# Two-layer trunk with Hyena, SSD, latent and windowed attention mixers, and FFN

A Trainium2 kernel in Tile, and a series of changes to it. Each change is traced through the code, then its result is given.

For each of two layers, `mixers` computes four branches (latent attention, Hyena convolution, sliding-window attention, SSD) and leaves them in the DRAM tiles `yd`, after which `out_proj` and `rest` follow. Precision is kept by splitting float32 operands into a high and a low `F32R` part and summing several matmuls in PSUM. Branches and projections are Python generators, and `interleave` decides the order in which their instructions are traced by stepping the flow with the smallest ratio of steps taken to its number. Semaphores are generated from that traced order, so a read is ordered after a write only if the write was traced first. Tiles come from pools with a fixed number of slots per tag: `"wraw"` and `"whl"` for weights, `"ps"` and `"pp"` for PSUM, `"X"` for large activations.

## The inputs

The reference program's inputs, by name, type and shape:

~~~text
x: float32 [1, 1024, 1024]
p: float32 [2, 1, 1024, 256]
emb_ln_g: float32 [1024]
emb_ln_b: float32 [1024]
w_in: float32 [2, 1024, 2728]
mla_q_norm: float32 [2, 256]
mla_kv_norm: float32 [2, 128]
mla_w_uq: float32 [2, 256, 384]
mla_w_ukv: float32 [2, 128, 512]
hy_conv_w: float32 [2, 3, 768]
hy_conv_b: float32 [2, 768]
hy_f_w1: float32 [2, 33, 64]
hy_f_b1: float32 [2, 64]
hy_f_freq: float32 [2, 64]
hy_f_w2: float32 [2, 64, 64]
hy_f_b2: float32 [2, 64]
hy_f_w3: float32 [2, 64, 1024]
hy_bias: float32 [2, 2, 256]
swa_sink: float32 [2, 4]
ssd_conv_w: float32 [2, 3, 768]
ssd_conv_b: float32 [2, 768]
ssd_dt_bias: float32 [2, 2, 4]
ssd_a_log: float32 [2, 2, 4]
ssd_d: float32 [2, 2, 4]
mix_norm_g: float32 [2, 1024]
w_out: float32 [2, 1024, 1024]
ln1_g: float32 [2, 1024]
ln1_b: float32 [2, 1024]
ffn_w_gate: float32 [2, 1024, 2816]
ffn_w_up: float32 [2, 1024, 2816]
ffn_conv_w: float32 [2, 3, 2816]
ffn_conv_b: float32 [2, 2816]
ffn_w_down: float32 [2, 2816, 1024]
ln2_g: float32 [2, 1024]
ln2_b: float32 [2, 1024]
ple_w_proj: float32 [2, 256, 1024]
ple_w_gate: float32 [2, 1024, 1024]
ple_b_gate: float32 [2, 1024]
ln3_g: float32 [2, 1024]
ln3_b: float32 [2, 1024]
~~~

## The kernel

This version passes the check below. Parts that the changes do not touch are left out, as marked.

~~~python
import math
from contextlib import ExitStack, contextmanager
import numpy as np
import concourse.bass as bass
import concourse.tile as tile
from concourse import mybir
from concourse._compat import with_exitstack
F32 = mybir.dt.float32
F32R = mybir.dt.float32r
AF = mybir.ActivationFunctionType
ALU = mybir.AluOpType
AX = mybir.AxisListType
PSUM = bass.MemoryType.PSUM
DRAM = bass.MemoryType.DRAM
RIGHT = "right"
L, T, D, FF = 2, 1024, 1024, 2816
NF = FF // 128
ALPHA = (2.0 * L) ** 0.25
LN_EPS, RMS_EPS = 1e-5, 1e-6
SQ2 = math.sqrt(2.0)
GAMMA = {1: 0.0, 2: SQ2, 3: -SQ2}
CHUNKS = ((0, 2), (2, 4), (4, 7), (7, 10), (10, 13), (13, 16), (16, 19), (19, 22))
C_HYC, C_SSDC, C_FFC, C_GQ, C_GKV, C_MIX, C_D, C_MLP, C_SINK, C_DTB, C_ALOG = (
    0, 24, 48, 136, 138, 139, 147, 151, 154, 158, 166)
NPP = 174
T_CQ, T_CKV, T_HY, T_SQ, T_SK, T_SV, T_Z, T_X, T_B, T_C = 0, 2, 3, 9, 11, 12, 13, 15, 17, 19
NT_IN = 21
def r(ap):
    return ap.bitcast(F32)
def interleave(*flows):
    live = [[g, 0, n] for g, n in flows]
    while live:
        f = min(live, key=lambda f: f[1] / f[2])
        try:
            next(f[0])
            f[1] += 1
        except StopIteration:
            live.remove(f)
def run(flow):
    for _ in flow:
        pass
class Trunk:
    def __init__(self, ctx, tc, t):
        self.ctx, self.tc, self.nc, self.t = ctx, tc, tc.nc, t
    def pool(self, st, name, bufs=1, **kw):
        return st.enter_context(self.tc.tile_pool(name=name, bufs=bufs, **({} if "space" in kw else {"reuse_waits": "tile"}), **kw))
    @contextmanager
    def in_order(self, *engines):
        traced = self.nc.cur_bb.bb.instructions
        last = traced[-1]
        yield
        start = next(k for k in reversed(range(len(traced))) if traced[k] is last) + 1
        prev = {}
        for i in traced[start:]:
            if i.engine in engines:
                if i.engine in prev:
                    self.tc.add_manual_dep(i, prev[i.engine], mybir.DependencyInfo(
                        mybir.DependencyClass.NoSync, mybir.DependencyReason.DATA), reason="in_order")
                prev[i.engine] = i.name
    def act(self, out, in_, func=AF.Copy, **kw):
        self.nc.scalar.activation(out, in_, func, **kw)
    def tt(self, out, a, b, op, eng=None):
        (eng or self.nc.vector).tensor_tensor(out, a, b, op=op)
    def stt(self, out, a, s, b, op0, op1):
        self.nc.vector.scalar_tensor_tensor(out, a, s, b, op0=op0, op1=op1)
    def split(self, hi, lo, src, eng=None):
        self.act(hi, src)
        self.tt(lo, src, r(hi), ALU.subtract, eng)
    def mm(self, out, terms):
        n = len(terms)
        for i, (a, b) in enumerate(terms):
            ins = self.nc.tensor.matmul(out, a, b, start=i == 0, stop=i == n - 1)
        return ins.ins
    @staticmethod
    def p3(ahi, alo, bhi, blo):
        return [(ahi, bhi), (ahi, blo), (alo, bhi)]
    def one(self, dt=F32):
        return self.ps1.tile([128, 512], dt, name="ps", tag="ps")
    def two(self):
        return self.ps2.tile([128, 1024], F32, name="pp", tag="pp")
    def load_w(self, src, shape, pool=None, tag="whl", eng=None, bufs=None):
        nc = self.nc
        raw = self.wp.tile(shape, F32, name="wraw", tag="wraw", bufs=2)
        nc.sync.dma_start(raw, src)
        pool = pool or self.wp
        kw = {"bufs": 4} if pool is self.wp else {"bufs": bufs} if bufs else {}
        hi = pool.tile(shape, F32R, name="wh", tag=tag, **kw)
        lo = pool.tile(shape, F32R, name="wl", tag=tag, **kw)
        self.split(hi, lo, raw, eng or nc.gpsimd)
        return hi, lo
    def new_x(self):
        ts = [[[self.xp.tile([128, 4, 512], F32R, name="x", tag="X") for _ in range(2)] for _ in range(2)] for _ in range(2)]
        return tuple([[ts[hf][kg][i] for hf in range(2)] for kg in range(2)] for i in range(2))
    @staticmethod
    def xcol(x, k, c0, n):
        return x[k // 4][c0 // 512][:, k % 4, c0 % 512:c0 % 512 + n]
# ... lines 97 to 109 left out
    def to_x_after(self, x, H, t0, t1, ins, pair=False):
        with self.tc.issue_after(ins):
            for i in range(t0, t1):
                self.to_x(x, H[i], i, pair)
    def load_ln(self, pool, g, b):
        gt = pool.tile([128, D], F32, name="lng", tag="lng")
        bt = pool.tile([128, D], F32, name="lnb", tag="lnb")
# ... lines 117 to 119 left out
    def layer_norm(self, h, gb, eps=None, first=None):
        nc = self.nc
        st = first or self.ln_half(h, 0)
        self.ln_half(h, 1, st)
        mv = self.sm.tile([128, 2], F32, name="mv")
        nc.vector.bn_aggr(mv, st)
        nb = self.sm.tile([128, 1], F32, name="nb")
        nc.vector.tensor_scalar(nb, mv[:, 0:1], -1.0, None, op0=ALU.mult)
        rs = self.sm.tile([128, 1], F32, name="rs")
# ... lines 129 to 131 left out
        def scale():
            self.act(h, h, AF.Identity, scale=rs, bias=nb)
# ... lines 134 to 139 left out
    def ln_half(self, h, i, st=None):
        if st is None:
            st = self.sm.tile([128, 2, 6], F32, name="st")
        self.nc.vector.bn_stats(st[:, i, :], h[:, i * 512:(i + 1) * 512])
        return st
    def constants(self):
        nc, t = self.nc, self.t
        cp = self.pool(self.ctx, "cst")
        self.ident = cp.tile([128, 128], F32, name="ident")
        nc.sync.dma_start(self.ident, t["c_ident"])
        self.tri = cp.tile([128, 2, 128], F32, name="tri")
        nc.sync.dma_start(self.tri, t["c_tri"])
        one = cp.tile([128, 1], F32, name="ones")
        nc.vector.memset(one, 1.0)
        self.ones = one.to_broadcast([128, 128])
        self.rope = cp.tile([128, 2, 8, 2, 16], F32, name="rope")
        nc.sync.dma_start(self.rope, t["c_rope"])
        self.eps_ln = cp.tile([128, 1], F32, name="eps_ln")
        nc.vector.memset(self.eps_ln, LN_EPS)
        self.eps_ln1 = cp.tile([128, 1], F32, name="eps_ln1")
        nc.vector.memset(self.eps_ln1, LN_EPS / ALPHA ** 2)
        self.zero = cp.tile([128, 1], F32, name="zero")
        nc.vector.memset(self.zero, 0.0)
        self.mhalf = cp.tile([128, 1], F32, name="mhalf")
        nc.vector.memset(self.mhalf, -0.5)
        self.pp = []
        for l in range(L):
            p = cp.tile([128, NPP], F32, name=f"pp{l}")
            nc.sync.dma_start(p, t["pp"][l])
            self.pp.append(p)
    def build(self):
        tc, ctx = self.tc, self.ctx
# ... lines 172 to 178 left out
        self.khat = [[self.dram.tile([128, 3 if q == 0 else 2, 512], F32, name=f"khat{l}_{q}")
                      for q in range(8)] for l in range(L)]
        x = None
        for l in range(L):
            with ExitStack() as st:
# ... lines 184 to 187 left out
                else:
                    x, late = nxt
                rows = self.mixers(l, x, mu, late, st)
                hst = ExitStack()
                H, lp, x, ins = self.out_proj(l, hst, *rows)
            nxt = self.rest(l, hst, H, lp, x, ins)
    def embed(self, mu):
        self.hres = self.dram.tile([T, D], F32, name="hres0")
        x = self.new_x()
        with ExitStack() as st:
            hp = self.pool(st, "hp0", 3)
            gb = self.load_ln(hp, self.t["emb_ln_g"], self.t["emb_ln_b"])
            for tt in range(8):
                h = hp.tile([128, D], F32, name="h", tag="h")
# ... lines 202 to 211 left out
    def sin_of(self, fp, out, pre):
        nc = self.nc
        k = fp.tile([64, T], F32, name="k")
# ... lines 215 to 219 left out
        for c in (c1, c2, c3):
            self.stt(pre, k, -c, pre, ALU.mult, ALU.add)
        nc.vector.tensor_scalar(pre, pre, 3.1415925, -3.1415925, op0=ALU.min, op1=ALU.max)
        self.act(out, pre, AF.Sin)
    def filters(self, l):
        nc, t, pp = self.nc, self.t, self.pp[l]
        with ExitStack() as st:
            f1 = self.pool(st, f"f1_{l}")
            s = f1.tile([128, T], F32R, name="s")
            sr = f1.tile([128, T], F32R, name="sr")
            w3h = f1.tile([128, T], F32R, name="w3h")
            w3l = f1.tile([128, T], F32R, name="w3l")
            with ExitStack() as s0:
                f0 = self.pool(s0, f"f0_{l}")
                feat = f0.tile([33, T], F32, name="feat")
                nc.sync.dma_start(feat, t["c_feat"])
                w1 = f0.tile([33, 64], F32, name="w1")
                nc.sync.dma_start(w1, t["hy_f_w1"][l])
                w2 = f0.tile([64, 64], F32, name="w2")
                nc.sync.dma_start(w2, t["hy_f_w2"][l])
                w3 = f0.tile([128, T], F32, name="w3")
# ... lines 241 to 244 left out
                for i, w in enumerate((w1, w2)):
                    pre = f0.tile([64, T], F32, name="pre")
# ... lines 247 to 251 left out
                    hn = f0.tile([64, T], F32, name=f"hn{i}")
# ... lines 253 to 263 left out
            fk = self.pool(st, f"fk_{l}")
            fl = lambda a: a.rearrange("p a c -> p (a c)")
            for n in range(2):
                cn = slice(n * 256, (n + 1) * 256)
                bias = f2.tile([1, 256], F32, name="bias")
                nc.sync.dma_start(bias, t["hy_bias"][l, :, cn])
                km = fk.tile([128, 8, 256], F32, name="km")
                kp = fk.tile([128, 8, 256], F32, name="kp")
                for tt in range(8):
                    cs = slice(tt * 128, (tt + 1) * 128)
                    dec = f2.tile([128, 2, 256], F32, name="dec")
                    nc.sync.dma_start(dec, t["c_decay"][tt])
                    hk = f2.tile([128, 2, 256], F32, name="hk")
# ... lines 277 to 287 left out
                for q, hi, lo in self.bruun(f2, fl(km), fl(kp), 256):
                    fm = self.load_f(f2, "c_fwd", q)
                    kt = f2.tile([128, 2, 256], F32, name="kt")
                    ps = self.one()
                    for j in range(2):
                        self.mm(ps[:, j * 256:(j + 1) * 256], [x for k in range(2) for x in self.p3(
                            fm[0][:, k, j * 128:(j + 1) * 128], fm[1][:, k, j * 128:(j + 1) * 128],
                            hi[:, k * 256:(k + 1) * 256], lo[:, k * 256:(k + 1) * 256])])
                    self.act(kt, ps.rearrange("p (j c) -> p j c", j=2))
                    if q == 0:
                        k2 = f2.tile([128, 256], F32, name="k2", bufs=1)
# ... lines 299 to 304 left out
    def load_f(self, pool, name, q):
        m = pool.tile([128, 2, 2, 256], F32R, name=name, tag=name)
        self.nc.gpsimd.dma_start(m, self.t[name][q])
        return m[:, 0], m[:, 1]
    def bruun(self, pool, zm, zp, C):
        nc = self.nc
        def B(a, i, n):
            return a[:, i * C:(i + n) * C]
        for kind in range(4):
            w = pool.tile([128, 4 * C], F32, name="l1", tag="l1")
            if kind < 2:
                self.tt(w, B(zm, 0, 4), B(zm, 4, 4), ALU.subtract if kind else ALU.add, nc.gpsimd if kind else nc.vector)
            else:
                sg = SQ2 if kind == 2 else -SQ2
                if kind == 2:
                    t0 = pool.tile([128, 2 * C], F32, name="t0", tag="l1a", bufs=1)
                    t1 = pool.tile([128, 2 * C], F32, name="t1", tag="l1b", bufs=1)
                    self.tt(t0, B(zp, 0, 2), B(zp, 4, 2), ALU.subtract, nc.gpsimd)
                    self.tt(t1, B(zp, 2, 2), B(zp, 6, 2), ALU.add)
                self.stt(B(w, 0, 2), B(zp, 6, 2), sg, t0, ALU.mult, ALU.add)
                self.stt(B(w, 2, 2), B(zp, 4, 2), -sg, t1, ALU.mult, ALU.add)
            if kind:
                bt = math.sqrt(2.0 - GAMMA[kind])
                u0 = pool.tile([128, 2 * C], F32, name="u0", tag="l2t", bufs=1)
                self.tt(B(u0, 0, 1), B(w, 0, 1), B(w, 2, 1), ALU.subtract)
                self.stt(B(u0, 1, 1), B(w, 3, 1), 1.0 - GAMMA[kind], B(w, 1, 1), ALU.mult, ALU.add)
            for s in range(2):
                v = pool.tile([128, 2 * C], F32, name="v", tag="l2")
                if kind == 0:
                    self.tt(v, B(w, 0, 2), B(w, 2, 2), ALU.subtract if s else ALU.add)
                else:
                    b = -bt if s else bt
                    self.stt(B(v, 0, 1), B(w, 3, 1), b, B(u0, 0, 1), ALU.mult, ALU.add)
                    self.stt(B(v, 1, 1), B(w, 2, 1), -b, B(u0, 1, 1), ALU.mult, ALU.add)
                hi = pool.tile([128, 2 * C], F32R, name="rh", tag="rh")
                lo = pool.tile([128, 2 * C], F32R, name="rl", tag="rl")
                self.split(hi, lo, v, nc.vector if s else nc.gpsimd)
                yield 2 * kind + s, hi, lo
    def conv_fft(self, l, n, pool, z, feature_major, out):
        nc = self.nc
        cn = slice(n * 256, (n + 1) * 256)
        def B(a, i, k):
            return a[:, :, i * 128:(i + k) * 128] if feature_major else a[:, i * 256:(i + k) * 256]
        def new(nb, name, **kw):
            if feature_major:
                return pool.tile([128, 2, nb * 128], F32, name=name, **kw)
            return pool.tile([128, nb * 256], F32, name=name, **kw)
        def spectrum(q, hi, lo):
            fm = self.load_f(pool, "c_fwd", q)
            kt = pool.tile([128, 2, 256], F32, name="kt")
            nc.sync.dma_start(kt, self.khat[l][q][:, 0:2, cn])
            zs = self.one()
            for j in range(2):
                self.mm(zs[:, j * 256:(j + 1) * 256], [x for k in range(2) for x in self.p3(
                    fm[0][:, k, j * 128:(j + 1) * 128], fm[1][:, k, j * 128:(j + 1) * 128],
                    hi[:, k * 256:(k + 1) * 256], lo[:, k * 256:(k + 1) * 256])])
            zv = zs.rearrange("p (j c) -> p j c", j=2)
            a = pool.tile([128, 2, 256], F32, name="pa")
            b = pool.tile([128, 2, 256], F32, name="pb", bufs=1)
            if q == 0:
                k2 = pool.tile([128, 256], F32, name="k2", bufs=1)
                nc.sync.dma_start(k2, self.khat[l][q][:, 2, cn])
                self.tt(a[:, 0, :], zv[:, 0, :], kt[:, 0, :], ALU.mult)
                self.tt(a[:, 1, :], zv[:, 1, :], k2, ALU.mult)
            else:
                self.tt(a, zv, kt[:, 0:1, :].to_broadcast([128, 2, 256]), ALU.mult)
            self.tt(b, zv, kt[:, 1:2, :].to_broadcast([128, 2, 256]), ALU.mult)
            self.tt(a[:, 0, :], a[:, 0, :], b[:, 1, :], ALU.subtract)
            self.tt(a[:, 1, :], a[:, 1, :], b[:, 0, :], ALU.add)
            ph = pool.tile([128, 2, 256], F32R, name="ph")
            pl = pool.tile([128, 2, 256], F32R, name="pl")
            self.split(ph, pl, a)
            return q, ph, pl
        polys = []
        st = {}
        def inverse(q, ph, pl):
            gm = self.load_f(pool, "c_inv", q)
            os = self.one()
            for j in range(2):
                cs = slice(j * 128, (j + 1) * 128)
                if feature_major:
                    terms = [x for k in range(2) for x in self.p3(ph[:, k, cs], pl[:, k, cs], gm[0][:, k, :], gm[1][:, k, :])]
                else:
                    terms = [x for k in range(2) for x in self.p3(gm[0][:, k, cs], gm[1][:, k, cs], ph[:, k, :], pl[:, k, :])]
                self.mm(os[:, j * 256:(j + 1) * 256], terms)
            ov = os.rearrange("p (c x) -> p c x", c=2) if feature_major else os
            if q % 2 == 0:
                st["first"] = new(2, "first", bufs=1)
                self.act(st["first"], ov)
                return
            first = st["first"]
            kind = q // 2
            w = new(4, "w", bufs=2)
            if kind == 0:
                self.tt(B(w, 0, 2), first, ov, ALU.add)
                self.tt(B(w, 2, 2), first, ov, ALU.subtract)
            else:
                bt = math.sqrt(2.0 - GAMMA[kind])
                s = new(2, "si", bufs=1)
                self.tt(s, first, ov, ALU.add)
                d = first
                self.tt(d, first, ov, ALU.subtract)
                self.stt(B(w, 0, 1), B(d, 1, 1), -1.0 / bt, B(s, 0, 1), ALU.mult, ALU.add)
                self.stt(B(w, 1, 1), B(d, 0, 1), -(1.0 - GAMMA[kind]) / bt, B(s, 1, 1), ALU.mult, ALU.add)
                self.act(B(w, 2, 1), B(d, 1, 1), scale=-1.0 / bt)
                self.act(B(w, 3, 1), B(d, 0, 1), scale=1.0 / bt)
            polys.append(w)
            if kind == 1:
                p, qq = polys
                ym = st["ym"] = new(8, "ym", bufs=1)
                self.tt(B(ym, 0, 4), p, qq, ALU.add, nc.gpsimd)
                self.tt(B(ym, 4, 4), p, qq, ALU.subtract, nc.gpsimd)
            elif kind == 2:
                self.tt(B(st["ym"], 0, 4), B(st["ym"], 0, 4), w, ALU.add, nc.gpsimd)
            elif kind == 3:
                p, qq = polys[2:]
                ym = st["ym"]
                for i, (src, c) in enumerate(((2, -1 / SQ2), (0, -1 / SQ2), (2, -1 / SQ2), (0, 1 / SQ2))):
                    if i == 0:
                        self.tt(B(p, 2, 2), B(p, 2, 2), B(qq, 2, 2), ALU.subtract)
                        self.tt(B(ym, 0, 2), B(ym, 0, 2), B(qq, 0, 2), ALU.add, nc.gpsimd)
                        self.tt(B(ym, 2, 2), B(ym, 2, 2), B(qq, 2, 2), ALU.add, nc.gpsimd)
                        self.tt(B(p, 0, 2), B(p, 0, 2), B(qq, 0, 2), ALU.subtract)
                    self.stt(B(ym, 2 * i, 2), B(p, src, 2), c, B(ym, 2 * i, 2), ALU.mult, ALU.add)
        ahead = None
        for q, hi, lo in self.bruun(pool, z, z, 256):
            nxt = spectrum(q, hi, lo)
            if ahead is not None:
                inverse(*ahead)
            ahead = nxt
            yield
        inverse(*ahead)
        out["y"] = st["ym"]
    def in_start(self, l, tile_i):
        if tile_i is None:
            w = self.load_w(self.t["w_krdt"][l], [128, 8, 40])
        else:
            w = self.load_w(self.t["w_in"][l, tile_i], [128, 8, 128])
        return w, self.two()
    def in_half(self, x, w, ps, hf):
        return self.mm(ps[0:w[0].shape[2], hf * 512:(hf + 1) * 512], [t for k in range(8) for t in self.p3(
            w[0][:, k, :], w[1][:, k, :], self.xcol(x[0], k, hf * 512, 512), self.xcol(x[1], k, hf * 512, 512))])
    def in_proj(self, l, x, tile_i):
        w, ps = self.in_start(l, tile_i)
        for hf in range(2):
            self.in_half(x, w, ps, hf)
            if hf == 0:
                yield
        return ps
    def conv3(self, out, ps, cw):
        self.act(out, ps, AF.Identity, scale=cw[:, 1:2], bias=cw[:, 3:4])
        self.stt(out[:, 1:T], ps[:, 0:T - 1], cw[:, 0:1], out[:, 1:T], ALU.mult, ALU.add)
        self.stt(out[:, 0:T - 1], ps[:, 1:T], cw[:, 2:3], out[:, 0:T - 1], ALU.mult, ALU.add)
    def mixers(self, l, x, mu, late, st0):
        nc, t, pp, tc = self.nc, self.t, self.pp[l], self.tc
        dr = lambda n, s: self.dram.tile(s, F32, name=f"{n}{l}")
        yd = [dr(f"y{g}", [128, 2, T]) for g in range(4)]
        x2d, zd = dr("x2", [128, 2, T]), dr("z", [128, 2, T])
        qd, kd, vd, cd = dr("sq", [128, 2, T]), dr("sk", [128, T]), dr("sv", [128, T]), dr("cq", [128, 3, T])
        res = {"z": zd}
        ss = self.sm.tile([128, 4, 8], F32, name="ss")
        def proj_ssd(su, head):
            ps = head[0][1]
            kd40 = self.wp.tile([40, T], F32, name="wraw", tag="wraw", bufs=2)
            self.act(kd40, ps[0:40])
            pt = self.one()
            ptv = pt[:, 0:320].rearrange("p (a b) -> p a b", b=40)
            for k in range(8):
                nc.tensor.transpose(ptv[:, k, :], kd40[:, k * 128:(k + 1) * 128], self.ident[0:40, 0:40])
            kr = mu.tile([128, 8, 32], F32, name="kr")
            krt = su.tile([128, 8, 32], F32, name="krt")
            v4 = lambda a: a.rearrange("p a (b c) -> p a b c", b=2)
            self.tt(v4(kr), v4(ptv[:, :, 0:32]), self.rope[:, 0], ALU.mult)
            self.tt(v4(krt), v4(ptv[:, :, 0:32])[:, :, ::-1, :], self.rope[:, 1], ALU.mult)
            self.tt(kr, kr, krt, ALU.add)
            res["kr"] = kr
            res["scal"] = self.ssd_scalars(l, su, ptv[:, :, 32:40])
            yield
            for g in range(2):
                for j, ti in enumerate((T_X, T_B, T_C)):
                    ps = (yield from self.in_proj(l, x, ti + g)) if j or g else head[1][1]
                    cv = su.tile([128, T], F32, name=f"s{j}{g}")
                    i = ti + g - T_X
                    self.conv3(cv, ps, pp[:, C_SSDC + 4 * i:C_SSDC + 4 * i + 4])
                    self.act(cv, cv, AF.Silu)
                    res[j, g] = cv
                    yield
        def plain(pr, ti, dst=None):
            ps = yield from self.in_proj(l, x, ti)
            cv = pr.tile([128, T], F32, name="cv")
            self.act(cv, ps)
            if dst is not None:
                nc.sync.dma_start(dst, cv)
            return cv
        def rank_norm(pr, cvs, k0):
            n = len(cvs)
            for hf in range(2):
                cs = slice(hf * 512, (hf + 1) * 512)
                sq = pr.tile([128, 512], F32, name="csq", bufs=1)
                self.act(sq, cvs[0][:, cs], AF.Square)
                if n == 2:
                    s1 = self.one()
                    self.act(s1, cvs[1][:, cs], AF.Square)
                    self.tt(sq, sq, s1, ALU.add)
                rs = self.inv_rms([sq], 128 * n)
                for j, cv in enumerate(cvs):
                    k = C_GQ + k0 + j
                    self.stt(cv[:, cs], cv[:, cs], pp[:, k:k + 1], rs, ALU.mult, ALU.mult)
            for j, cv in enumerate(cvs):
                nc.sync.dma_start(cd[:, k0 + j], cv)
        def proj_hy(pr, v, x1):
            for i in range(6):
                if i in (2, 4):
                    yield from plain(pr, T_Z + i // 4, zd[:, i // 4])
                    yield
                ps = yield from self.in_proj(l, x, T_HY + i)
                cv = pr.tile([128, T], F32, name="cv")
                self.conv3(cv, ps, pp[:, C_HYC + 4 * i:C_HYC + 4 * i + 4])
                if i >= 4:
                    nc.sync.dma_start(x2d[:, i - 4, :], cv)
                else:
                    dst = (v, x1)[i // 2]
                    for hf in range(2):
                        pt = self.one()
                        for j in range(4):
                            c0 = (hf * 4 + j) * 128
                            nc.tensor.transpose(pt[:, j * 128:(j + 1) * 128], cv[:, c0:c0 + 128], self.ident)
                        self.act(dst[:, hf * 4:hf * 4 + 4, (i % 2) * 128:(i % 2) * 128 + 128],
                                 pt.rearrange("p (j c) -> p j c", j=4))
                yield
        def proj_rest(pr):
            ckv = yield from plain(pr, T_CKV)
            yield
            yield from plain(pr, T_SV, vd)
            rank_norm(pr, [ckv], 2)
            yield
            cq = [(yield from plain(pr, T_CQ))]
            yield
            cq.append((yield from plain(pr, T_CQ + 1)))
            yield
            rank_norm(pr, cq, 0)
            yield from plain(pr, T_SK, kd)
            yield
            for i in range(2):
                yield from plain(pr, T_SQ + i, qd[:, i])
                yield
        def hyena(hu, hy, v, x1):
            flat = lambda a: a.rearrange("p a c -> p (a c)")
            o = {}
            yield from self.conv_fft(l, 0, hy, flat(v), False, o)
            for i in range(4):
                cs = slice(i * 512, (i + 1) * 512)
                self.tt(flat(v)[:, cs], o["y"][:, cs], flat(x1)[:, cs], ALU.mult, nc.gpsimd if i % 2 else nc.vector)
            x2 = hu.tile([128, 2, T], F32, name="x2", tag="x1")
            nc.sync.dma_start(x2, x2d)
            yield
            yield from self.conv_fft(l, 1, hy, flat(v), True, o)
            for hf in range(2):
                cs = slice(hf * 512, (hf + 1) * 512)
                self.tt(x2[:, :, cs], x2[:, :, cs], o["y"][:, :, cs], ALU.mult, nc.gpsimd if hf else nc.vector)
                sq = flat(v)[:, hf * 1024:hf * 1024 + 1024]
                nc.sync.dma_start(yd[1][:, :, cs], x2[:, :, cs])
                self.squares(ss, 1, hf, [x2[:, j, cs] for j in range(2)], [sq[:, j * 512:(j + 1) * 512] for j in range(2)])
                yield
        with ExitStack() as st:
            with ExitStack() as ssu:
                head = [self.in_start(l, i) for i in (None, T_X)]
                for hf in range(2):
                    for h in head:
                        ins = self.in_half(x, *h, hf)
                    if hf == 0 and late:
                        late(ins)
                su = self.pool(ssu, f"su{l}", side=RIGHT)
                interleave((self.filters(l), 27), (proj_ssd(su, head), 12))
                hu = self.pool(st, f"hu{l}")
                v = hu.tile([128, 8, 256], F32, name="v")
                x1 = hu.tile([128, 8, 256], F32, name="x1")
                with ExitStack() as sp:
                    pr = self.pool(sp, f"ph{l}", 2)
                    interleave((self.ssd(l, sp, res, yd[3], ss), 27), (proj_hy(pr, v, x1), 16))
            with ExitStack() as s2:
                pr = self.pool(s2, f"pr{l}", 2)
                hy = self.pool(s2, f"hy{l}", 2)
                interleave((hyena(hu, hy, v, x1), 19), (proj_rest(pr), 14))
        rp = self.pool(st0, f"rp{l}", 2)
        rows, ahead = {}, {}
        def out_ahead():
            for _ in range(30):
                yield
            rows[1] = self.out_weights(l, 1, self.wp)
            for hf in range(2):
                ahead[hf] = y = rp.tile([128, 2, 512], F32, name="y")
                nc.sync.dma_start(y, yd[1][:, :, hf * 512:(hf + 1) * 512])
                yield
        with ExitStack() as sa:
            m1 = self.pool(sa, f"m1_{l}")
            w2 = self.pool(sa, f"w2_{l}", 2)
            interleave((self.mla(l, sa, m1, yd[0], cd, res["kr"]), 40), (self.swa(l, w2, yd[2], qd, kd, vd), 20), (out_ahead(), 36))
        return yd, ss, rp, rows, ahead
    def token_sums(self, out, sq):
        nc = self.nc
# ... lines 606 to 611 left out
    def inv_rms(self, sq, n):
        nc = self.nc
        m = self.sm.tile([128, 4], F32, name="ms")
# ... lines 615 to 620 left out
        return pb
    def squares(self, ss, g, hf, y, sq):
        for j in range(2):
            self.act(sq[j], y[j], AF.Square)
        self.tt(sq[0], sq[0], sq[1], ALU.add, self.nc.gpsimd)
        self.token_sums(ss[:, g, hf * 4:hf * 4 + 4], [sq[0]])
    def ssd_scalars(self, l, mu, dtr):
        nc, pp = self.nc, self.pp[l]
        new = lambda n: mu.tile([128, 8, 8], F32, name=n)
        bc = lambda c: pp[:, c:c + 8].unsqueeze(1).to_broadcast([128, 8, 8])
        xx, e, z, z2, dt, A = (new(n) for n in ("s_x", "s_e", "s_z", "s_z2", "s_dt", "s_A"))
        self.tt(xx, dtr, bc(C_DTB), ALU.add)
# ... lines 633 to 644 left out
        ea = mu.tile([128, 8], F32, name="s_ea")
# ... lines 646 to 658 left out
        dsum = mu.tile([128, 2], F32, name="dsum")
# ... lines 660 to 663 left out
    def ssd(self, l, ss, res, yd, sums):
        nc = self.nc
        dt, A, acs, w, dec, dsum, eacs = res["scal"]
        sp = self.pool(ss, f"sp{l}")
        s2 = self.pool(ss, f"sq{l}", 2)
        xt = [sp.tile([128, 8, 128], F32, name=f"xt{g}") for g in range(2)]
        prev = [sp.tile([128, 8, 2, 128], F32, name=f"prev{g}") for g in range(2)]
# ... lines 671 to 673 left out
        def jv(a, c, g, n):
            return a[:, c, :].rearrange("p (d h) -> p d h", d=2)[:, :, 2 * g:2 * g + 2].unsqueeze(3).to_broadcast([128, 2, 2, n])
        def states(c, g):
            cs = slice(c * 128, (c + 1) * 128)
            xT, BT = res[0, g], res[1, g]
            pt = self.one()
            nc.tensor.transpose(pt[:, 0:128], xT[:, cs], self.ident)
            nc.tensor.transpose(pt[:, 128:256], BT[:, cs], self.ident)
            self.act(xt[g][:, c, :], pt[:, 0:128])
            bt = [s2.tile([128, 128], F32R, name=f"bt{i}") for i in range(2)]
            self.split(*bt, pt[:, 128:256])
            xd = s2.tile([128, 2, 2, 64], F32, name="xd")
# ... lines 686 to 689 left out
            xh = [s2.tile([128, 256], F32R, name=f"xd{i}") for i in range(2)]
# ... lines 691 to 707 left out
        def weights(c, g):
            cs = slice(c * 128, (c + 1) * 128)
            bh = [s2.tile([128, 128], F32R, name=f"bh{i}") for i in range(2)]
            ch = [s2.tile([128, 128], F32R, name=f"ch{i}") for i in range(2)]
            self.split(*bh, res[1, g][:, cs], nc.gpsimd)
            self.split(*ch, res[2, g][:, cs], nc.gpsimd)
            bc = self.one()
            bv = bc.rearrange("p (d h t) -> p d h t", d=2, h=2)
            Lm = s2.tile([128, 2, 2, 128], F32, name="Lm")
# ... lines 717 to 725 left out
            cbm = s2.tile([128, 2, 128], F32, name="cbm")
            self.tt(cbm, pc[:, 0:128].unsqueeze(1).to_broadcast([128, 2, 128]), self.tri, ALU.mult)
            self.tt(Lm, Lm, cbm.unsqueeze(2).to_broadcast([128, 2, 2, 128]), ALU.mult)
            wt = s2.tile([128, 2, 128], F32, name="wt")
            self.tt(wt, Lm[:, 0], Lm[:, 1], ALU.add)
            wh = [s2.tile([128, 256], F32R, name=f"wt{i}") for i in range(2)]
            self.split(*wh, wt.rearrange("p h t -> p (h t)"))
            ph = [s2.tile([128, 256], F32R, name=f"pr{i}") for i in range(2)]
            self.split(*ph, prev[g][:, c].rearrange("p d x -> p (d x)"), nc.gpsimd)
            self.mm(pc[:, 256:512], self.p3(ch[0], ch[1], ph[0], ph[1]))
            yo = s2.tile([128, 2, 2, 64], F32, name="yo")
            self.tt(yo, pc[:, 256:512].rearrange("p (d h x) -> p d h x", d=2, h=2), jv(eacs, c, g, 64), ALU.mult)
            self.tt(yo[:, 0], yo[:, 0], yo[:, 1], ALU.add, nc.gpsimd)
            xs = [s2.tile([128, 128], F32R, name=f"xs{i}") for i in range(2)]
            self.split(*xs, xt[g][:, c, :], nc.gpsimd)
            return c, g, wh, yo, xs
        def output(c, g, wh, yo, xs):
            cs = slice(c * 128, (c + 1) * 128)
            y = res[1, g]
            py = self.one()
            nc.tensor.transpose(py[:, 256:384], yo[:, 0].rearrange("p h x -> p (h x)"), self.ident)
            yt = s2.tile([128, 128], F32, name="yt")
# ... lines 748 to 768 left out
        for g in range(2):
            nc.sync.dma_start(res[2, g], res["z"][:, g, :])
            self.act(res[2, g], res[2, g], AF.Silu)
            self.stt(res[1, g], res[0, g], dsum[:, g:g + 1], res[1, g], ALU.mult, ALU.add)
            self.tt(res[1, g], res[1, g], res[2, g], ALU.mult, nc.gpsimd if g else nc.vector)
        yield
        for hf in range(2):
            cs = slice(hf * 512, (hf + 1) * 512)
            for g in range(2):
                nc.sync.dma_start(yd[:, g, cs], res[1, g][:, cs])
            self.squares(sums, 3, hf, [res[1, g][:, cs] for g in range(2)], [res[0, g][:, cs] for g in range(2)])
            yield
    def mla(self, l, sa, m1, yd, cd, kr):
# ... lines 782 to 784 left out
        cn = [m1.tile([128, 2, T], F32R, name=f"cn{i}") for i in range(2)]
        V = [m1.tile([128, 8, 4, 64], F32R, name=f"V{i}") for i in range(2)]
        kT = [[self.xp.tile([128, 2, T], F32R, name="kT", tag="X") for _ in range(2)] for _ in range(2)]
        v4 = lambda a: a.rearrange("p a (b c) -> p a b c", b=2)
        with ExitStack() as sc:
            mc = self.pool(sc, f"mc{l}")
            ck = [mc.tile([128, T], F32R, name=f"ck{i}") for i in range(2)]
            for k in (2, 0, 1):
                raw = mc.tile([128, T], F32, name="cq", bufs=2)
# ... lines 794 to 801 left out
            def kv(tt):
# ... lines 803 to 806 left out
                ks = mc.tile([128, 4, 96], F32, name="ks", bufs=2)
# ... lines 808 to 829 left out
        def qu(tt):
# ... lines 831 to 834 left out
            qs = m2.tile([128, 4, 96], F32, name="qs")
            qt = m2.tile([128, 4, 32], F32, name="qt", bufs=1)
            self.act(qs[:, :, 0:64], pv[:, :, 0:64])
            rp = lambda i: self.rope[:, i, tt:tt + 1].to_broadcast([128, 4, 2, 16])
            self.tt(v4(qs[:, :, 64:96]), v4(pv[:, :, 64:96]), rp(0), ALU.mult)
            self.tt(v4(qt), v4(pv[:, :, 64:96])[:, :, ::-1, :], rp(1), ALU.mult)
            self.tt(qs[:, :, 64:96], qs[:, :, 64:96], qt, ALU.add, nc.gpsimd)
            return qs
        def qT(qs):
# ... lines 844 to 846 left out
            hl = [m2.tile([96, 512], F32R, name=f"qT{i}", bufs=3) for i in range(2)]
# ... lines 848 to 852 left out
        def scores(u):
# ... lines 854 to 860 left out
            mx = m2.tile([128, 1], F32, name="mx", bufs=4)
            nc.vector.reduce_max(mx, s, axis=AX.X)
            nc.vector.tensor_scalar(mx, mx, -sc, None, op0=ALU.mult)
            P = m2.tile([128, T], F32, name="P", bufs=2)
            sm = m2.tile([128, 1], F32, name="smr", bufs=4)
# ... lines 866 to 869 left out
        PT = {}
        def probs(u, P):
            qp, h, jj = u
            if jj == 0:
                PT[qp, h] = [self.xp.tile([128, 8, 256], F32R, name="PT", tag="X") for _ in range(2)]
            o = slice(jj * 128, (jj + 1) * 128)
            hi, lo = PT[qp, h]
            for kh in range(2):
                pt = self.one()
                for j in range(4):
                    c0 = (kh * 4 + j) * 128
                    nc.tensor.transpose(pt[:, j * 128:(j + 1) * 128], P[:, c0:c0 + 128], self.ident)
                self.split(hi[:, kh * 4:kh * 4 + 4, o], lo[:, kh * 4:kh * 4 + 4, o], pt.rearrange("p (j q) -> p j q", j=4))
        def values(u):
            qp, h, _ = u
            hi, lo = PT.pop((qp, h))
            po = self.one()
            self.mm(po[0:64, 0:256], [z for k in range(8) for z in self.p3(V[0][:, k, h, :], V[1][:, k, h, :], hi[:, k, :], lo[:, k, :])])
            yt = m2.tile([64, 256], F32, name="yt")
            self.act(yt, po[0:64, 0:256])
            nc.sync.dma_start(yd[(h % 2) * 64:(h % 2) * 64 + 64, h // 2, qp * 256:(qp + 1) * 256], yt)
        units = [(qp, h, jj) for qp in range(4) for h in range(4) for jj in range(2)]
        Ps = {}
        N = len(units)
# ... lines 894 to 908 left out
    def swa(self, l, w2, yd, qd, kd, vd):
        nc, t, pp = self.nc, self.t, self.pp[l]
        V = [w2.tile([128, 8, 128], F32R, name=f"sV{i}", bufs=1) for i in range(2)]
        load = lambda src: self.wp.tile([128, T], F32, name="wraw", tag="wraw", bufs=2)
        raw = load(vd)
        nc.sync.dma_start(raw, vd)
        for hf in range(2):
            pt = self.one()
# ... lines 917 to 920 left out
        for kv in range(2):
            ab = w2.tile([128, 2, 384], F32, name="ab", bufs=1)
            nc.sync.dma_start(ab, t["c_alibi"][:, 2 * kv:2 * kv + 2, :])
            Q = [w2.tile([128, T], F32R, name=f"Q{h}", bufs=1) for h in range(2)]
            KH = w2.tile([128, T], F32R, name="KH", bufs=1)
            KL = w2.tile([128, T], F32R, name="KL", bufs=1)
            half = [slice(0, 64), slice(64, 128)]
            raw = load(kd)
            nc.sync.dma_start(raw, kd)
            a, b = half[kv], half[1 - kv]
            self.act(KH[a], raw[a])
            self.act(KH[b], raw[a])
            self.tt(KL[a], raw[a], r(KH[a]), ALU.subtract)
            self.tt(KL[b], raw[a], r(KH[a]), ALU.subtract, nc.gpsimd)
            raw = load(qd)
            nc.sync.dma_start(raw, qd[:, kv, :])
            for j in range(2):
                a, b = half[j], half[1 - j]
# ... lines 939 to 941 left out
            def scores(n):
                k0, k1 = max(0, n - 1), min(8, n + 2)
                nk = k1 - k0
                o0 = (k0 - n + 1) * 128
                qs = slice(n * 128, (n + 1) * 128)
                mx = w2.tile([128, 2], F32, name="wmx")
                sm = w2.tile([128, 2], F32, name="wsm")
                es = w2.tile([128, 2], F32, name="wes")
                S = []
                c0 = C_SINK + 2 * kv
                for h in range(2):
                    ps = self.one()
                    self.mm(ps[:, 0:nk * 128], [(Q[h][:, qs], KH[:, k0 * 128:k1 * 128]), (Q[h][:, qs], KL[:, k0 * 128:k1 * 128])])
                    s = w2.tile([128, 384], F32, name="ws", tag=f"ws{h}")[:, 0:nk * 128]
                    nc.vector.tensor_tensor_reduce(out=s, in0=ps[:, 0:nk * 128], in1=ab[:, h, o0:o0 + nk * 128], scale=1.0,
                                                   scalar=pp[:, c0 + h:c0 + h + 1], op0=ALU.add, op1=ALU.max,
                                                   accum_out=mx[:, h:h + 1])
                    S.append(s)
                self.tt(es, pp[:, c0:c0 + 2], mx, ALU.subtract)
                nc.vector.tensor_scalar(mx, mx, -1.0, None, op0=ALU.mult)
# ... lines 962 to 969 left out
            def values(n, S):
                k0, k1 = max(0, n - 1), min(8, n + 2)
                nk = k1 - k0
                qs = slice(n * 128, (n + 1) * 128)
                PT = [w2.tile([128, 3, 256], F32R, name=f"wpt{i}") for i in range(2)]
                for b in range(0, nk, 2):
                    nb = min(2, nk - b)
                    pt = self.one()
                    for bb in range(nb):
# ... lines 979 to 985 left out
                yt = w2.tile([64, 2, 128], F32, name="wyt")
                self.act(yt, po[0:64, 0:256].rearrange("p (g q) -> p g q", g=2))
                for g in range(2):
                    nc.sync.dma_start(yd[g * 64:g * 64 + 64, kv, qs], yt[:, g])
            pend = None
            for n in range(8):
# ... lines 992 to 997 left out
    def out_weights(self, l, g, pool):
        out = []
        for k in (2 * g, 2 * g + 1):
            raw = self.wp.tile([128, D], F32, name="wraw", tag="wraw", bufs=2)
            self.nc.sync.dma_start(raw, self.t["w_out"][l, k * 128:(k + 1) * 128, :])
            kw = {"tag": "whl", "bufs": 4} if pool is self.wp else {"tag": "wo"}
            hl = [pool.tile([128, D], F32R, name="wo", **kw) for _ in range(2)]
            gain = self.pp[l][:, C_MIX + k:C_MIX + k + 1]
            self.act(hl[0], raw, scale=gain)
            self.stt(hl[1], raw, gain, r(hl[0]), ALU.mult, ALU.subtract)
            out.append(hl)
        return out
    def out_proj(self, l, st, yd, ss, rp, w, ahead):
# ... lines 1011 to 1013 left out
        with ExitStack() as so:
            op = self.pool(so, f"op{l}", 8)
            sp = self.pool(so, f"os{l}", 2)
            rs = self.sm.tile([128, 4, 8], F32, name="rsg")
            def features(yn, g, hf, y=None):
                summed = y is not None
                if not summed or g == 3:
                    y = rp.tile([128, 2, 512], F32, name="y")
                    nc.sync.dma_start(y, yd[g][:, :, hf * 512:(hf + 1) * 512])
                k = 2 * (g // 2)
                self.split(yn[0][hf][:, k:k + 2], yn[1][hf][:, k:k + 2], y)
                if not summed:
                    sq = sp.tile([128, 2, 512], F32, name="sq")
                    self.squares(ss, g, hf, [y[:, j] for j in range(2)], [sq[:, j] for j in range(2)])
            def scales(g):
                nc.vector.tensor_scalar(rs[:, g, :], ss[:, g, :], ALPHA ** 2 / 256, ALPHA ** 2 * RMS_EPS, op0=ALU.mult, op1=ALU.add)
                nc.gpsimd.tensor_tensor(rs[:, g, :], rs[:, g, :], self.mhalf.to_broadcast([128, 8]), op=ALU.pow)
            def product(tt, g, yn):
                ts = slice((tt % 4) * 128, (tt % 4) * 128 + 128)
                for oh in range(2):
# ... lines 1034 to 1040 left out
                    else:
                        tmp = sp.tile([128, 512], F32, name="tmp")
# ... lines 1043 to 1045 left out
            def new():
                ts = [self.xp.tile([128, 4, 512], F32R, name="yn", tag="X") for _ in range(4)]
                return ts[0::2], ts[1::2]
# ... lines 1049 to 1051 left out
            H = [hp.tile([128, D], F32, name="H", tag="H") for _ in range(8)]
# ... lines 1053 to 1073 left out
            E = mybir.EngineType
# ... lines 1075 to 1089 left out
    def rest(self, l, st, H, lp, x, ins):
# ... lines 1091 to 1107 left out
        ed = self.dram.tile([128, 8, D], F32, name=f"ple{l}")
# ... lines 1109 to 1111 left out
        if not last:
            x3 = self.new_x()
            self.hres = self.dram.tile([T, D], F32, name=f"hres{l + 1}")
        ends = []
        def late2(i):
            self.to_x(x2, H[6 + i], 6 + i, True)
        pend3 = []
        def norm3(tt, part):
            pend3[tt][part](*[tt == 7] * part)
            if part:
                nc.sync.dma_start((t["out"] if last else self.hres)[tt * 128:(tt + 1) * 128, :], H[tt])
# ... lines 1123 to 1137 left out
        def late3(ins):
            self.to_x_after(x3, H, 4, 8, ins)
            st.close()
        return x3, late3
    def ffn(self, l, x, H, late, end, ed):
        nc, t, pp = self.nc, self.t, self.pp[l]
        xh, xl = x
        with ExitStack() as st:
# ... lines 1146 to 1149 left out
            def gate_up(f):
# ... lines 1151 to 1160 left out
                tg = ft.tile([128, T], F32, name="tg")
# ... lines 1162 to 1166 left out
                hl = [fp.tile([128, T], F32R, name="F", tag="F") for _ in range(2)]
# ... lines 1168 to 1206 left out
    def ple_proj(self, l, pool, big, ed):
        nc, t = self.nc, self.t
        wq = [self.load_w(t["ple_w_proj"][l, k * 128:(k + 1) * 128, :], [128, D]) for k in range(2)]
        def prepare(tt):
            pr = pool.tile([128, 256], F32, name="pr")
# ... lines 1212 to 1215 left out
            pT = [pool.tile([128, 256], F32R, name=f"pT{i}") for i in range(2)]
# ... lines 1217 to 1219 left out
        for tt in range(8):
# ... lines 1221 to 1223 left out
            e = big.tile([128, D], F32, name="tg")
# ... lines 1225 to 1232 left out
    def ple(self, l, x, H, ed, late, end):
        nc, t = self.nc, self.t
        xh, xl = x
        with ExitStack() as st:
            p2 = self.pool(st, f"p2{l}", 2)
            wp = self.pool(st, f"pw{l}", 11)
            bg = p2.tile([128, D], F32, name="bg", bufs=1)
            E = mybir.EngineType
            nc.sync.dma_start(bg, t["ple_b_gate"][l].to_broadcast([128, D]))
            for oh in range(2):
# ... lines 1243 to 1248 left out
                with self.in_order(*[E.DVE, E.Activation, E.Pool][:3 * oh]):
                    for tt in range(8):
                        e = p2.tile([128, 512], F32, name="e2")
# ... lines 1252 to 1257 left out
                        sg = p2.tile([128, 512], F32, name="sg")
# ... lines 1259 to 1267 left out
def trunk_kernel(ctx, tc, t):
    Trunk(ctx, tc, t).build()
# ... lines 1270 to 1317 left out
def _layout(a):
    f = np.float32
    A = {k: np.asarray(v) for k, v in a.items()}
# ... lines 1321 to 1337 left out
    def conv(c0, w, b, n):
        k = np.concatenate([w, b[:, None, :]], 1)
        pp[:, :, c0:c0 + 4 * n] = k.reshape(L, 4, n, 128).transpose(0, 3, 2, 1).reshape(L, 128, 4 * n)
# ... lines 1341 to 1354 left out
def kernel(**inputs):
# ... lines 1356 to 1359 left out
    for name, a in {**_layout(inputs), **_constants()}.items():
        a = np.ascontiguousarray(a)
        arrays[f"in_{name}_dram"] = a
        aps[name] = nc.dram_tensor(f"in_{name}_dram", a.shape, mybir.dt.from_np(a.dtype), kind="ExternalInput").ap()
    aps["out"] = nc.dram_tensor("out_0_dram", (T, D), F32, kind="ExternalOutput").ap()
# ... lines 1365 to 1369 left out
~~~

## The check

Each version is built for the chip and then run in the instruction-level simulator with its race detector on. The run must end, and the outputs must be finite and agree with the reference within bounds. A version can fail by a data race (a PSUM bank conflict among them), a semaphore race, a deadlock, NaN or inf, wrong values, a read of memory that it has not written, or a refusal by the build. The simulator fills memory that was never written with NaN and refuses most reads of bytes that still belong to an earlier tile. Tile gives a tile its slot at its first write; tiles of one tag take their slots in the order in which the code first writes them, while other ready work may be reordered; a deadlock over slots is found when the kernel is built.

## Change 1, to the kernel above

~~~diff
--- before.py
+++ after.py
@@ -581,7 +581,7 @@
                 x1 = hu.tile([128, 8, 256], F32, name="x1")
                 with ExitStack() as sp:
                     pr = self.pool(sp, f"ph{l}", 2)
-                    interleave((self.ssd(l, sp, res, yd[3], ss), 27), (proj_hy(pr, v, x1), 16))
+                    interleave((self.ssd(l, sp, res, yd[3], ss), 27), (proj_hy(pr, v, x1), 6))
             with ExitStack() as s2:
                 pr = self.pool(s2, f"pr{l}", 2)
                 hy = self.pool(s2, f"hy{l}", 2)
~~~

The change lowers the weight of `proj_hy` from 16 to 6 in its `interleave` with `ssd`, so that `proj_hy` is advanced less often per step of `ssd`. Two things are to be checked: whether both halves of `zd` are written by `plain` in `proj_hy` before `ssd` loads `res["z"]`, and whether the `two()` tile held across the `yield` in `in_proj` leaves `ssd` the slots it needs.

`proj_hy` has 16 steps: each of six passes yields once in `in_proj` and once at its end, and passes 2 and 4 add two each, one in `plain` and one after it. It writes `zd[:, 0]` in step 6 and `zd[:, 1]` in step 12. The number beside a flow equals its step count here (16), for `hyena` (19) and for `proj_rest` (14); parts of `ssd` are left out, and its 27 is taken the same way.

`ssd` issues `nc.sync.dma_start(res[2, g], res["z"][:, g, :])` before the first of its last three yields, in step 25. With weight 6, step 6 of `proj_hy` competes at 5/6 and follows step 23 of `ssd`, in time. Step 12 competes at 11/6, which `ssd` would pass only after 50 steps. The load for `g` = 1 is therefore traced before the write of `zd[:, 1]`, and that write is ordered behind it. The load fetches DRAM never written, which is NaN.

The `two()` tile is tag `"pp"` of `ps2`, kept over one yield; the PSUM tiles of `states`, `weights` and `output` whose allocation is printed come from `one()` in `ps1`.

Verdict: it produces NaN or inf.

Result: the version produced NaN or inf.

~~~text
NonfiniteError: z0_392 has 131072 nan elements, 100%
~~~

## Change 2, to the kernel above

~~~diff
--- before.py
+++ after.py
@@ -428,10 +428,9 @@
                     self.stt(B(ym, 2 * i, 2), B(p, src, 2), c, B(ym, 2 * i, 2), ALU.mult, ALU.add)
         ahead = None
         for q, hi, lo in self.bruun(pool, z, z, 256):
-            nxt = spectrum(q, hi, lo)
             if ahead is not None:
                 inverse(*ahead)
-            ahead = nxt
+            ahead = spectrum(q, hi, lo)
             yield
         inverse(*ahead)
         out["y"] = st["ym"]
@@ -448,8 +447,6 @@
         w, ps = self.in_start(l, tile_i)
         for hf in range(2):
             self.in_half(x, w, ps, hf)
-            if hf == 0:
-                yield
         return ps
     def conv3(self, out, ps, cw):
         self.act(out, ps, AF.Identity, scale=cw[:, 1:2], bias=cw[:, 3:4])
@@ -482,7 +479,7 @@
             yield
             for g in range(2):
                 for j, ti in enumerate((T_X, T_B, T_C)):
-                    ps = (yield from self.in_proj(l, x, ti + g)) if j or g else head[1][1]
+                    ps = self.in_proj(l, x, ti + g) if j or g else head[1][1]
                     cv = su.tile([128, T], F32, name=f"s{j}{g}")
                     i = ti + g - T_X
                     self.conv3(cv, ps, pp[:, C_SSDC + 4 * i:C_SSDC + 4 * i + 4])
@@ -490,7 +487,7 @@
                     res[j, g] = cv
                     yield
         def plain(pr, ti, dst=None):
-            ps = yield from self.in_proj(l, x, ti)
+            ps = self.in_proj(l, x, ti)
             cv = pr.tile([128, T], F32, name="cv")
             self.act(cv, ps)
             if dst is not None:
@@ -515,9 +512,8 @@
         def proj_hy(pr, v, x1):
             for i in range(6):
                 if i in (2, 4):
-                    yield from plain(pr, T_Z + i // 4, zd[:, i // 4])
-                    yield
-                ps = yield from self.in_proj(l, x, T_HY + i)
+                    plain(pr, T_Z + i // 4, zd[:, i // 4])
+                ps = self.in_proj(l, x, T_HY + i)
                 cv = pr.tile([128, T], F32, name="cv")
                 self.conv3(cv, ps, pp[:, C_HYC + 4 * i:C_HYC + 4 * i + 4])
                 if i >= 4:
@@ -533,20 +529,20 @@
                                  pt.rearrange("p (j c) -> p j c", j=4))
                 yield
         def proj_rest(pr):
-            ckv = yield from plain(pr, T_CKV)
+            ckv = plain(pr, T_CKV)
             yield
-            yield from plain(pr, T_SV, vd)
+            plain(pr, T_SV, vd)
             rank_norm(pr, [ckv], 2)
             yield
-            cq = [(yield from plain(pr, T_CQ))]
+            cq = [plain(pr, T_CQ)]
             yield
-            cq.append((yield from plain(pr, T_CQ + 1)))
+            cq.append(plain(pr, T_CQ + 1))
             yield
             rank_norm(pr, cq, 0)
-            yield from plain(pr, T_SK, kd)
+            plain(pr, T_SK, kd)
             yield
             for i in range(2):
-                yield from plain(pr, T_SQ + i, qd[:, i])
+                plain(pr, T_SQ + i, qd[:, i])
                 yield
         def hyena(hu, hy, v, x1):
             flat = lambda a: a.rearrange("p a c -> p (a c)")
@@ -575,17 +571,17 @@
                     if hf == 0 and late:
                         late(ins)
                 su = self.pool(ssu, f"su{l}", side=RIGHT)
-                interleave((self.filters(l), 27), (proj_ssd(su, head), 12))
+                interleave((self.filters(l), 27), (proj_ssd(su, head), 7))
                 hu = self.pool(st, f"hu{l}")
                 v = hu.tile([128, 8, 256], F32, name="v")
                 x1 = hu.tile([128, 8, 256], F32, name="x1")
                 with ExitStack() as sp:
                     pr = self.pool(sp, f"ph{l}", 2)
-                    interleave((self.ssd(l, sp, res, yd[3], ss), 27), (proj_hy(pr, v, x1), 16))
+                    interleave((self.ssd(l, sp, res, yd[3], ss), 27), (proj_hy(pr, v, x1), 6))
             with ExitStack() as s2:
                 pr = self.pool(s2, f"pr{l}", 2)
                 hy = self.pool(s2, f"hy{l}", 2)
-                interleave((hyena(hu, hy, v, x1), 19), (proj_rest(pr), 14))
+                interleave((hyena(hu, hy, v, x1), 19), (proj_rest(pr), 7))
         rp = self.pool(st0, f"rp{l}", 2)
         rows, ahead = {}, {}
         def out_ahead():
~~~

The change turns `in_proj` and `plain` into ordinary functions, adjusts the `interleave` weights to the fewer steps, and calls `inverse` before `spectrum` in `conv_fft`. Two things are to be checked: whether every caller of `in_proj` and `plain` gets a finished tile rather than a generator, and whether both halves of `zd` are written in `proj_hy` before `ssd` loads `res["z"]`.

`in_proj` and `plain` now contain no `yield`, so a call runs both `in_half` passes and returns `ps` or `cv` itself. The printed callers match: `proj_ssd`, `plain` and `proj_hy` assign `self.in_proj(...)` directly, and `proj_rest` takes `ckv` and `cq` from plain calls. The remaining yields are 7 in `proj_ssd`, 6 in `proj_hy` and 7 in `proj_rest`, equal to the new numbers.

`proj_hy` yields once per pass, so `zd[:, 0]` is written in step 3 and `zd[:, 1]` in step 5. Step 5 competes at 4/6 against 18/27 of `ssd`; on the tie `min` takes `ssd`, the first listed, so step 5 follows step 19 of `ssd`. Taking 27 as `ssd`'s yield count, the load of `res["z"]` precedes the last three yields, in step 25, so both halves are traced first.

In `conv_fft`, `ahead` still carries `q, ph, pl` of the previous `q`. The calls of `inverse` keep their order, and `bruun` is not advanced between `inverse` and `spectrum`, so `hi` and `lo` also stay those of the current `q`.

Verdict: it passes the check.

Result: the version passed the check.

## Change 3, to the kernel above

~~~diff
--- before.py
+++ after.py
@@ -28,6 +28,10 @@
 def r(ap):
     return ap.bitcast(F32)
 def interleave(*flows):
+    if len(flows) == 2:
+        for g, n in reversed(flows):
+            run(g)
+        return
     live = [[g, 0, n] for g, n in flows]
     while live:
         f = min(live, key=lambda f: f[1] / f[2])
@@ -428,10 +432,9 @@
                     self.stt(B(ym, 2 * i, 2), B(p, src, 2), c, B(ym, 2 * i, 2), ALU.mult, ALU.add)
         ahead = None
         for q, hi, lo in self.bruun(pool, z, z, 256):
-            nxt = spectrum(q, hi, lo)
             if ahead is not None:
                 inverse(*ahead)
-            ahead = nxt
+            ahead = spectrum(q, hi, lo)
             yield
         inverse(*ahead)
         out["y"] = st["ym"]
~~~

The change makes `interleave` run two flows one after the other, the second first, leaves three flows interleaved, and calls `inverse` before `spectrum` in `conv_fft`. Two things are to be checked: whether `proj_ssd`, `proj_hy` and `proj_rest` need no data or slots that only `filters`, `ssd` and `hyena` provide, and whether `inverse` finds the `ph`, `pl` and `first` of its own `q` intact.

`proj_ssd` reads `x`, `head`, weights and constants; `head` is computed before `interleave`. `proj_hy` and `proj_rest` read `x`, weights and constants such as `ident` and `pp`. `khat` comes from `filters`, but its printed reader is `conv_fft` under `hyena`, called after `filters` ended. The reverse dependence stays: as before the change, `proj_hy` writes both halves of `zd` before `ssd` loads `res["z"]`, and `v`, `x1` and `x2d` before `hyena`.

Slots are freed inside each projection flow. One `in_proj` takes one `"wraw"`, two `"whl"` and one `"pp"` tile; its own split and matmuls finish with the weights, and the next `act` or `conv3` reads the PSUM tile. `cv` has two slots, and `proj_rest` needs at most two at once, `ckv` with the `T_SV` tile or the two of `cq`.

In `conv_fft`, `inverse(*ahead)` reads the previous `q`'s `ph` and `pl` before `spectrum` writes the next pair, so one pair is live against two slots. `first` is written at even `q` and used at the following odd `q`; only `bruun` and `spectrum` run in between, and neither uses that tile. The last call handles `q` = 7.

Verdict: it passes the check.

Result: the version passed the check.
